# A change to a kernel

A Trainium2 kernel in raw Bass. Each change is traced through the code before it is run; then its result is given, and at the end why.

## The inputs

From the reference program:

~~~python
D_MODEL = 1024
BATCH = 1
SEQ = 256
DEPTH = 2
HEAD_DIM = 64
H_FOX = 4
H_DIFF = 4
H_STICK = 4
DIFF_V_DIM = 2 * HEAD_DIM
W_FOX = H_FOX * HEAD_DIM
W_DIFF_QK = 2 * H_DIFF * HEAD_DIM
W_DIFF = H_DIFF * DIFF_V_DIM
W_STICK = H_STICK * HEAD_DIM
N_BRANCH = 3
ROPE_THETA = 500000.0
ROPE_DIM = HEAD_DIM // 4
D_FF = 2816
CONV_WIDTH = 3
Q_BLOCK = 128
NORM_EPS = 1e-6
SPLITS = (W_FOX, W_FOX, W_FOX, W_DIFF_QK, W_DIFF_QK, W_DIFF, W_STICK, W_STICK, W_STICK, H_FOX, N_BRANCH * D_MODEL)
N_IN = 3 * W_FOX + 2 * W_DIFF_QK + W_DIFF + 3 * W_STICK + H_FOX + N_BRANCH * D_MODEL
kernel_name = "hybrid_fox_diff_stickbreaking_convffn"
_drawn_inputs = setup_inputs
def setup_inputs(seed: int = 0) -> dict:
    key = jax.random.key(seed)
    ks = jax.random.split(key, 20)
    f32 = jnp.float32
    nrm = lambda k, shp, s: jax.random.normal(k, shp, f32) * s
    return {
        'x': nrm(ks[0], (BATCH, SEQ, D_MODEL), 1.0),
        'attn_norm_g': 1.0 + nrm(ks[1], (DEPTH, D_MODEL), 0.02),
        'w_in': nrm(ks[2], (DEPTH, D_MODEL, N_IN), D_MODEL ** -0.5),
        'forget_bias': 2.0 + nrm(ks[3], (DEPTH, H_FOX), 0.5),
        'lam_q1': nrm(ks[4], (DEPTH, HEAD_DIM), 0.1),
        'lam_k1': nrm(ks[5], (DEPTH, HEAD_DIM), 0.1),
        'lam_q2': nrm(ks[6], (DEPTH, HEAD_DIM), 0.1),
        'lam_k2': nrm(ks[7], (DEPTH, HEAD_DIM), 0.1),
        'diff_subln_g': 1.0 + nrm(ks[8], (DEPTH, DIFF_V_DIM), 0.02),
        'w_br_fox': nrm(ks[9], (DEPTH, W_FOX, D_MODEL), W_FOX ** -0.5),
        'w_br_diff': nrm(ks[10], (DEPTH, W_DIFF, D_MODEL), W_DIFF ** -0.5),
        'w_br_stick': nrm(ks[11], (DEPTH, W_STICK, D_MODEL), W_STICK ** -0.5),
        'w_out': nrm(ks[12], (DEPTH, D_MODEL, D_MODEL), D_MODEL ** -0.5),
        'ffn_norm_g': 1.0 + nrm(ks[13], (DEPTH, D_MODEL), 0.02),
        'w_up': nrm(ks[14], (DEPTH, D_MODEL, 2 * D_FF), D_MODEL ** -0.5),
        'conv_w': nrm(ks[15], (DEPTH, CONV_WIDTH, 2 * D_FF), CONV_WIDTH ** -0.5),
        'conv_b': nrm(ks[16], (DEPTH, 2 * D_FF), 0.02),
        'w_down': nrm(ks[17], (DEPTH, D_FF, D_MODEL), D_FF ** -0.5),
        'final_norm_g': 1.0 + nrm(ks[18], (D_MODEL,), 0.02),
    }
def setup_inputs(seed=0):
    import zlib
    import numpy as np
    out = dict(_drawn_inputs(seed))
    spreads = {}
    factors = {'diff_subln_g': 5.201, 'ffn_norm_g': 2.912, 'conv_b': 2.925, 'final_norm_g': 2.908}
    for name, (base, spread) in spreads.items():
        noise = np.random.default_rng([zlib.crc32(name.encode()), seed]).standard_normal(out[name].shape)
        drawn = base * np.exp(spread * noise) if base else spread * noise
        out[name] = __import__('jax').numpy.asarray(drawn.astype(out[name].dtype))
    for name, factor in factors.items():
        out[name] = (out[name] * factor).astype(out[name].dtype)
    return out
~~~

## The kernel

This version passes the check below. Parts that the changes do not touch are left out, as marked.

~~~python
import math
import concourse.bass as bass
import numpy as np
from concourse import mybir
# ... lines 5 to 10 stand in the diff
P = 128
D = 1024
S = 256
DEPTH = 2
HD = 64
MT = S // P
KC = D // P
COLS = 512
PIECE = 2 * COLS
RING = 6
QKV = 3072
QKV_BLOCKS = QKV // COLS
GATE_BLOCKS = 3 * D // COLS
OUT_BLOCKS = D // COLS
D_FF = 2816
STEPS = D_FF // (2 * P)
PER_BLOCK = 4
P_GATES = PER_BLOCK * QKV_BLOCKS
P_BRANCH = P_GATES + PER_BLOCK * GATE_BLOCKS
P_OUT = P_BRANCH + PER_BLOCK * OUT_BLOCKS
P_FFN = P_OUT + PER_BLOCK * OUT_BLOCKS
PIECES = P_FFN + 6 * STEPS
# ... lines 33 to 38 stand in the diff
G_ATTN, G_FFN, WF, FBIAS, SUBLN, NOW = 0, 8, 16, 48, 52, 180
CONV = NOW
PARAMS = CONV + 16 * STEPS
LAMS = 4 * HD
O_STICK, O_DIFF, O_FOX = 0, 256, 768
LAM_INIT = [0.8 - 0.6 * math.exp(-0.3 * l) for l in range(DEPTH)]
QUARTERS = [(0, 0), (0, 1), (1, 0), (1, 1), (0, 2), (0, 3), (1, 2), (1, 3)]
TICKS = 8 * 3
# ... lines 47 to 53 stand in the diff
class Tally:
    def __init__(self, sem):
        self.sem, self.base, self.n = sem, 0, 0
    def link(self, eng, ins):
        ins.then_inc(self.sem, 1)
        self.n += 1
        eng.wait_ge(self.sem, self.base + self.n)
    def enter(self, i, per_turn):
        kept = (self.base, self.n)
        self.base, self.n = self.base + self.n + i * per_turn, 0
        return kept
    def leave(self, kept, turns, per_turn):
        assert self.n == per_turn, (self.n, per_turn)
        self.base, self.n = kept[0], kept[1] + turns * per_turn
def build(nc, x_in, stream, params, lam_rows, rope_in, g_final, out):
    def sb(name, shape, dt=F32):
        return nc.alloc_sbuf_tensor(name, shape, dt)
    def sem(name):
        return nc.alloc_semaphore(name)
# ... lines 73 to 76 left out
    a_hi = sb("a_hi", [P, KC, S], F32R)
    a_lo = sb("a_lo", [P, KC, S], F32R)
    b_hi = sb("b_hi", [P, KC, S], F32R)
    b_lo = sb("b_lo", [P, KC, S], F32R)
    qkv = sb("qkv", [P, MT, QKV])
    gates = sb("gates", [P, MT, 3 * D])
    rows = sb("rows", [P, MT, D])
# ... lines 84 to 87 left out
    wf_hi = sb("wf_hi", [P, 4 * KC], F32R)
    wf_lo = sb("wf_lo", [P, 4 * KC], F32R)
    rope = sb("rope", [P, 2, 64])
    staged = sb("staged", [P, 2, 2 * MT * P])
    turned = sb("turned", [P, 2, 4 * P])
# ... lines 93 to 109 stand in the diff
    later_bf = sb("later_bf", [P, P], BF16)
    later = sb("later", [P, P])
    tri_ones = sb("tri_ones", [P, 2 * P])
    ones_later = sb("ones_later", [P, 2 * P])
    neg_from = sb("neg_from", [P, 2 * P])
    zero_bf = sb("zero_bf", [P, COLS], BF16)
# ... lines 116 to 125 stand in the diff
        return ps[3 + 2 * (unit % 2) + c]
    raw_landed = [sem(f"raw_landed{i}") for i in range(RING)]
    landed_uses = [len(range(i, PIECES, RING)) for i in range(RING)]
# ... lines 129 to 135 stand in the diff
    lam_sums = sem("lam_sums")
    lam_exps = sem("lam_exps")
    ident_ready = sem("ident_ready")
# ... lines 139 to 145 stand in the diff
    r_row_ready = sem("r_row_ready")
    norm_hi = sem("norm_hi")
    norm_lo = sem("norm_lo")
    now_ready = sem("now_ready")
# ... lines 150 to 155 stand in the diff
    logf_ready = sem("logf_ready")
# ... lines 157 to 169 left out
    stick_exps = sem("stick_exps")
# ... lines 171 to 178 stand in the diff
    o_lo = sem("o_lo")
# ... lines 180 to 191 left out
    h_ready = sem("h_ready")
# ... lines 193 to 199 stand in the diff
    pool_step = Tally(sem("pool_step"))
# ... lines 201 to 206 left out
    block = nc.Block()
# ... lines 208 to 215 stand in the diff
                .then_inc(raw_landed[slot], 16)
        with sp.Fori(0, DEPTH) as l:
            for k in range(RING):
# ... lines 219 to 222 left out
            for k in range(PIECES % RING):
                n = PIECES - PIECES % RING + k
                load(l, n, k, l * PIECES + n + 1)
# ... lines 226 to 232 stand in the diff
    def _(pool):
        g = nc.gpsimd
        pool_step.link(pool, g.memset(ident[:], 0.0))
# ... lines 236 to 238 left out
        cut(ident[:], ALU.not_equal, 1.0, 1, -1).then_inc(ident_ready, 1)
# ... lines 240 to 246 stand in the diff
        cut(ident_bf[:], ALU.not_equal, 1.0, 1, -1)
        cut(mask_bf[:], ALU.is_ge, NEG, 1, -1)
# ... lines 249 to 253 left out
        def stage(u, unit, q_col):
            pool.wait_ge(unit_turned, unit + 1)
            dst = staged[:, u % 2, :].rearrange("p (a m n) -> p a m n", a=2, m=MT)
# ... lines 257 to 271 left out
        def keep_later(tile):
            d = diagonals(tile)
# ... lines 274 to 280 stand in the diff
            stage(SB, unit + SB, STICK + P * i).then_inc(unit_staged, 1)
# ... lines 282 to 285 left out
        def merge(l, j, m):
# ... lines 287 to 289 left out
            g.tensor_tensor(rows[:, m, j * COLS:(j + 1) * COLS], stick, fox, ALU.add).then_inc(mixed_ready, 1)
        def step_taps(l, s, par):
            pool.wait_ge(conv_done, 2 * (l * STEPS + s) + 2)
# ... lines 293 to 295 left out
        with pool.Fori(0, DEPTH) as l:
# ... lines 297 to 300 left out
            with pool.Fori(0, 2) as i:
                kept_turn = pool_step.enter(i, 4)
# ... lines 303 to 311 left out
                    step_taps(l, 2 * i + k + 1, (k + 1) % 2)
# ... lines 313 to 318 stand in the diff
        def round_piece(l, n, slot, r, free=None):
# ... lines 320 to 339 stand in the diff
                kc = 2 * i + k
# ... lines 341 to 352 stand in the diff
        def softmax_exp(l, i, u, c):
# ... lines 354 to 356 left out
            for q, (lo, hi) in enumerate(((0, P), (P, 3 * P))):
                col = 2 * c + q
                ins = a.activation(prob[:, u % 2, c, lo:hi], sc[:, lo:hi], ACT.Exp,
                                   bias=stats[:, u % 2, 0, col:col + 1],
                                   accum_out=stats[:, u % 2, 1, col:col + 1])
# ... lines 362 to 378 left out
        def round_pair(ready, value, bank, dst, i, done):
            act.wait_ge(ready, value)
            a.activation(pair(dst, i), ps[bank][:], ACT.Copy).then_inc(done, 1)
        def conv_begin(l, s, par, p):
            act.wait_ge(up_read, 4 + 2 * (STEPS * l + s) + p + 1)
            if p == 0:
                act.wait_ge(taps_ready, STEPS * l + s + 1)
            for g in range(2):
                c = 4 * (2 * p + g)
                ins = a.activation(conv[:, par, p, g, :], hidden[:, p, g, :], ACT.Identity,
                                   scale=taps[:, par, c + 2:c + 3], bias=taps[:, par, c + 3:c + 4])
            ins.then_inc(conv_begun, 1)
        def gate_tanh(l, s, par, p):
            act.wait_ge(conv_done, 4 + 2 * (STEPS * l + s) + p + 1)
            a.activation(squash[:, par, p, :], conv[:, par, p, 0, :], ACT.Tanh, scale=0.5).then_inc(tanh_done, 1)
        def round_h(l, s, par, p):
            act.wait_ge(h_ready, 2 * (STEPS * l + s) + p + 1)
            a.activation(a_hi[:, 2 * par + p, :], conv[:, par, p, 0, :], ACT.Copy).then_inc(h_hi, 1)
        def finish_step(l, s, par, j):
            if j == 0:
                gate_tanh(l, s, par, 1)
            if j == 1:
# ... lines 401 to 415 left out
                    gate_tanh(l, s, par, 0)
# ... lines 417 to 438 stand in the diff
                    B = 3 * i + b
# ... lines 440 to 447 stand in the diff
            act_step.link(act, a.activation(logf[:, 1, :], logf[:, 0, :], ACT.Abs))
# ... lines 449 to 455 stand in the diff
                        if tick == turn:
# ... lines 457 to 469 left out
                                    read_prob(k + c, u, c)
# ... lines 471 to 493 stand in the diff
                    a.activation(g, g, ACT.Tanh, scale=0.5).then_inc(gates_ready, 1)
# ... lines 495 to 499 left out
                for k in range(2, PER_BLOCK):
                    ahead(l, P_BRANCH + PER_BLOCK * j + k)
            ahead(l, P_OUT)
# ... lines 503 to 518 stand in the diff
            mlp_step(l, 0, 0, (P_FFN, 0, 0, 4))
# ... lines 520 to 522 left out
            for s in (STEPS - 2, STEPS - 1):
                mlp_step(l, s, s % 2, (P_FFN + 4 + 6 * (s - 1), 0, 0, 6))
# ... lines 525 to 533 stand in the diff
        def rest(l, n, slot):
            dve.wait_ge(hi_ready, l * PIECES + n + 1)
            v.tensor_tensor(w_lo[:, slot, :], raw[:, slot, :], w_hi[:, slot, :].bitcast(F32), ALU.subtract) \
                .then_inc(split_done, 1)
        def ahead(l, used, i=0, per=0):
# ... lines 539 to 558 stand in the diff
                kc = 2 * i + k
                ins = v.scalar_tensor_tensor(out=lo[:, kc, :], in0=ps[banks[i]][:, k * S:(k + 1) * S],
                                             scalar=now[:, gain + kc:gain + kc + 1],
                                             in1=hi[:, kc, :].bitcast(F32), op0=ALU.mult, op1=ALU.subtract)
            ins.then_inc(norm_lo, 1)
        def rest_pair(ready, value, bank, hi, lo, i, done):
            dve.wait_ge(ready, value)
            v.tensor_tensor(pair(lo, i), ps[bank][:], pair(hi, i).bitcast(F32), ALU.subtract).then_inc(done, 1)
# ... lines 567 to 581 left out
        def softmax_scale(l, i, u, c):
# ... lines 583 to 586 left out
            if u != FX and c == 1:
                dve_step.link(dve, v.tensor_scalar(r, r, lam[:, 7:8], None, ALU.mult))
                for q, (lo, hi) in enumerate(parts):
                    ins = v.scalar_tensor_tensor(out=prob[:, u % 2, 0, lo:hi], in0=prob[:, u % 2, 1, lo:hi],
# ... lines 591 to 598 left out
            else:
                dve_step.link(dve, ins)
        def subln_square(l, i):
# ... lines 602 to 619 stand in the diff
            dve.wait_ge(stick_logs, 4 * l + 2 * i + c + 1)
            v.scalar_tensor_tensor(out=prob_t[:, 0, c, :], in0=score_bank(0, c)[:, 0:384], scalar=0.0,
                                   in1=prob[:, 0, c, :], op0=ALU.max, op1=ALU.add).then_inc(stick_softplus, 1)
        def scale_hidden(l, s, par, p, piece):
            dve.wait_ge(piece_used, RING + PIECES * l + piece + 2 * p + 2)
            dve.wait_ge(r_row_ready, l + 1)
            v.tensor_tensor(hidden[:, p], ps[2 * par + p][:].rearrange("p (g t) -> p g t", g=2),
                            r_row[:].unsqueeze(1).broadcast_to([P, 2, S]), ALU.mult).then_inc(up_read, 1)
        def conv_finish(l, s, par, p):
            dve.wait_ge(conv_begun, 2 * (STEPS * l + s) + p + 1)
            for tap in (1, 0):
                back = 2 - tap
                for g in range(2):
                    c = 4 * (2 * p + g)
                    y = conv[:, par, p, g, back:S]
                    ins = v.scalar_tensor_tensor(out=y, in0=hidden[:, p, g, 0:S - back],
# ... lines 636 to 640 left out
        def gate_value(l, s, par, p):
            dve.wait_ge(tanh_done, 2 * (STEPS * l + s) + p + 1)
            t, gate, value = squash[:, par, p, :], conv[:, par, p, 0, :], conv[:, par, p, 1, :]
            dve_step.link(dve, v.scalar_tensor_tensor(out=t, in0=t, scalar=1.0, in1=gate, op0=ALU.add, op1=ALU.mult))
            v.tensor_tensor(gate, t, value, ALU.mult).then_inc(h_ready, 1)
        def rest_h(l, s, par, p):
            dve.wait_ge(h_hi, 2 * (STEPS * l + s) + p + 1)
            v.tensor_tensor(a_lo[:, 2 * par + p, :], conv[:, par, p, 0, :], a_hi[:, 2 * par + p, :].bitcast(F32),
                            ALU.subtract).then_inc(h_lo, 1)
        def finish_step(l, s, par, j):
            if j == 0:
                gate_value(l, s, par, 0)
# ... lines 653 to 669 left out
        def add_out(ready, value, bank, m, j, done):
            dve.wait_ge(ready, value)
            part = x[:, m, j * COLS:(j + 1) * COLS]
            v.scalar_tensor_tensor(out=part, in0=ps[bank][:], scalar=0.5, in1=part,
                                   op0=ALU.mult, op1=ALU.add).then_inc(done, 1)
# ... lines 675 to 694 stand in the diff
            v.tensor_tensor(wf_lo[:], now[:, WF:WF + 4 * KC], wf_hi[:].bitcast(F32), ALU.subtract) \
# ... lines 696 to 699 left out
            v.tensor_reduce(lam[:, 0:2], products, AX.X, ALU.add).then_inc(lam_sums, 1)
# ... lines 701 to 711 left out
            for m in range(MT):
                ins = v.scalar_tensor_tensor(out=logf[:, 0, 4 * m:4 * m + 4], in0=ps[OUT_BANK][:, 4 * m:4 * m + 4],
# ... lines 714 to 744 left out
            for j in range(OUT_BLOCKS):
                for m in range(MT):
# ... lines 747 to 749 left out
                    for b in range(3):
                        if m == 0:
                            dve.wait_ge(branch_ready, 6 * l + 3 * j + b + 1)
                        else:
                            dve.wait_ge(piece_used, RING + PIECES * l + P_BRANCH + PER_BLOCK * j + (1, 3, 4)[b])
                        v.scalar_tensor_tensor(out=gated[m][b], in0=gate_cols(m, j)[:, 2 - b, :], scalar=1.0,
# ... lines 756 to 766 stand in the diff
            ahead(l, P_OUT + 1)
            for i in (2, 3):
# ... lines 769 to 788 stand in the diff
                kept_turn = dve_step.enter(i, 8)
# ... lines 790 to 796 left out
            for k, (j, m) in enumerate(((0, 0), (0, 1), (1, 0), (1, 1))):
                if k < 3:
                    add_out(down_ready, 3 * l + k + 1, 4 + 2 * m + j, m, j, x_ready)
# ... lines 800 to 810 stand in the diff
        def product(out_ap, left, right, start, stop):
            (lh, ll), (rh, rl) = left, right
            t.matmul(out_ap, lh, rh, start=start, stop=False, skip_group_check=True)
            t.matmul(out_ap, lh, rl, start=False, stop=False, skip_group_check=True)
            return t.matmul(out_ap, ll, rh, start=False, stop=stop, skip_group_check=True)
        def left_of(act_pair, kc, m):
            return [z[:, kc, m * P:(m + 1) * P] for z in act_pair]
        def right_of(slot, k):
            return [z[:, slot, k * COLS:(k + 1) * COLS] for z in (w_hi, w_lo)]
        def quarter(l, n, slot, act_pair, bank, m, i):
            if m == 0:
                pe.wait_ge(split_done, RING + PIECES * l + n + 1)
            for k in range(2):
                ins = product(bank[:], left_of(act_pair, 2 * i + k, m), right_of(slot, k),
                              start=(i == 0 and k == 0), stop=(i == 3 and k == 1))
            if m == 1:
                ins.then_inc(piece_used, 1)
            elif i == 3:
                ins.then_inc(half_ready, 1)
        def turn_rows(src, i, bank, done):
            for k in range(2):
                for m in range(MT):
# ... lines 833 to 838 stand in the diff
                ins = t.transpose(ps[QK_BANK][:, b * P:(b + 1) * P], staged[:, u % 2, b * P:(b + 1) * P], ident[:])
# ... lines 840 to 843 left out
        def add(out_ap, left, right, start=False, stop=False):
            return t.matmul(out_ap, left, right, start=start, stop=stop, skip_group_check=True)
# ... lines 846 to 925 left out
        def up(l, s, par, slots, piece):
            for j in range(4):
                if j % 2 == 0:
                    pe.wait_ge(up_read, 2 * (STEPS * l + s) + j // 2 + 1)
                pe.wait_ge(split_done, RING + PIECES * l + piece + j + 1)
                chunk(l, s, par, j, range(KC), slots[j]).then_inc(piece_used, 1)
        def spread_factor(l):
            pe.wait_ge(r_ready, 2 * l + 2)
# ... lines 934 to 937 left out
        def first_up(l, n2, slots):
            for j in range(4):
                pe.wait_ge(split_done, RING + PIECES * l + P_FFN + j + 1)
                for i in range(2):
# ... lines 942 to 947 stand in the diff
                        pe.wait_ge(norm_lo, 4 * n2 + i + 1)
                    last = chunk(l, 0, 0, j, (2 * i, 2 * i + 1), slots[j])
                last.then_inc(piece_used, 1)
                if j == 1:
                    spread_factor(l)
        def down(l, s, par, slots, piece, final=False):
# ... lines 954 to 978 stand in the diff
                    for m, i in QUARTERS:
                        if i == 0:
# ... lines 981 to 993 stand in the diff
                for tick in range(TICKS):
                    for u, (first, score, third, value) in enumerate(UNIT_TICKS):
# ... lines 996 to 1003 left out
                    b = tick // 8
# ... lines 1005 to 1011 stand in the diff
            pe.wait_ge(diff_ready, 2 * l + 2)
            turn_rows(o_all, 1, O_BANKS[1], o_turned)
            turn_rows(o_all, 2, O_BANKS[2], o_turned)
            pe.wait_ge(out_read, UNITS * (l + 1))
            turn_rows(o_all, 3, O_BANKS[3], o_turned)
            for j in range(OUT_BLOCKS):
# ... lines 1018 to 1024 stand in the diff
            for half in range(2):
                for j in range(OUT_BLOCKS):
                    for m in range(MT):
# ... lines 1028 to 1035 left out
                        for i in (2 * half, 2 * half + 1):
                            if j == 0 and m == 0:
# ... lines 1038 to 1044 stand in the diff
                add(ps[4 + b][:], zero_bf[:, 0:P], zero_bf[:], start=True)
            with pe.Fori(0, 4) as turn:
# ... lines 1047 to 1082 left out
    conv = np.concatenate([conv_w, conv_b[None]], axis=0)
    conv = conv.reshape(4, 2, STEPS, 2, P).transpose(4, 2, 3, 1, 0).reshape(P, 16 * STEPS)
# ... lines 1085 to 1116 left out
~~~

## The check

Each version is built for the chip and then run in the instruction-level simulator with its race detector on. The run must end, and the outputs must be finite and agree with the reference within bounds. A version can fail by a data race, a semaphore race, a deadlock, NaN or inf, wrong values, a read of memory that it has not written, or a refusal by the build. The simulator fills memory that was never written with NaN and refuses most reads of bytes that still belong to an earlier tile.

## Change 1, to the kernel above

~~~diff
--- before.py
+++ after.py
@@ -5,6 +5,7 @@
 F32 = mybir.dt.float32
 F32R = mybir.dt.float32r
 BF16 = mybir.dt.bfloat16
+I32 = mybir.dt.int32
 ALU = mybir.AluOpType
 ACT = mybir.ActivationFunctionType
 AX = mybir.AxisListType
@@ -33,6 +34,7 @@
 HALVES = QKV_BLOCKS + GATE_BLOCKS + OUT_BLOCKS
 EPS = 1e-6
 NEG = -1e30
+READ_AT_START = 6
 UNITS = 8
 STICK, FOX, DIFF = 0, 256, 1536
 V_STICK, V_FOX, V_DIFF = 1024, 1280, 2560
@@ -47,7 +49,7 @@
 D0, D1, SB, FX = range(4)
 UNIT_TICKS = [(2, 4, 8, 10), (7, 9, 13, 15), (11, 13, 17, 20), (15, 17, 21, 23)]
 SUBLN_TICK = 18
-IN_TURN = 2 * 4 + 2 + 6
+IN_TURN = 2 * 4 + 2 + 3 + 10
 SOFT = {D0: 0, D1: 1, FX: 2}
 TURNS = {D0: 0, D1: 1, FX: 2}
 SPLIT_TICKS = [3, 5, 7, 9, 11, 13, 15, 17, 19, 21, 23, 24]
@@ -93,17 +95,16 @@
     prob = sb("prob", [P, 2, 2, 384])
     prob_t = rows[:, :, 0:768].rearrange("p u (c n) -> p u c n", c=2)
     square = rows[:, :, 768:D]
+    f_row = square[0:4, 1, :]
     decay = sb("decay", [P, 2, 3 * P])
     logf = sb("logf", [P, 3, 8])
     stats = sb("stats", [P, 2, 3, 4])
-    norm = sb("norm", [P, 5, 8])
-    rinv = sb("rinv", [P, 8])
+    norm = sb("norm", [P, 4, 4])
     r_tok = sb("r_tok", [P, 4])
     r_row = sb("r_row", [P, S])
     lam_in = sb("lam_in", [P, DEPTH, LAMS])
     lam_first = sb("lam_first", [P, DEPTH, 2])
     lam = sb("lam", [P, 8])
-    eps = sb("eps", [P, 2])
     ident = sb("ident", [P, P])
     ident_bf = sb("ident_bf", [P, P], BF16)
     mask_bf = sb("mask_bf", [P, P], BF16)
@@ -116,10 +117,12 @@
     conv = gates[:, 0, 0:2048].rearrange("p (s c g t) -> p s c g t", s=2, c=2, g=2)
     squash = gates[:, 1, 0:1024].rearrange("p (s c t) -> p s c t", s=2, c=2)
     g_fin = gates[:, 1, 2048:3072]
+    unused = (gates[:, 1, 1024:2048], gates[:, 0, 2048:3072])
     hidden = gates[:, 0, 2048:3072].rearrange("p (c g t) -> p c g t", c=2, g=2)
     gated = [[qkv[:, m, b * COLS:(b + 1) * COLS] for b in range(3)] for m in range(MT)]
     ps = [nc.alloc_psum_tensor(f"bank{b}", [P, COLS], F32) for b in range(8)]
     QK_BANK, OUT_BANK = 2, 7
+    QKV_BANKS = ((0, 1), (6, 7), (4, 5))
     ATTN_BANKS, FFN_BANKS = (2, 3, 4, 5), (6, 7, 4, 5)
     O_BANKS, MIXED_BANKS = (2, 3, 4, 7), (0, 1, 4, 5)
     def score_bank(unit, c):
@@ -129,7 +132,7 @@
     hi_ready = sem("hi_ready")
     split_done = sem("split_done")
     piece_used = sem("piece_used")
-    x_loaded = sem("x_loaded")
+    x_loaded = [sem(f"x_loaded{j}") for j in range(2)]
     params_loaded = sem("params_loaded")
     g_loaded = sem("g_loaded")
     consts_ready = sem("consts_ready")
@@ -139,7 +142,6 @@
     x_ready = sem("x_ready")
     mix_added = sem("mix_added")
     squares_ready = sem("squares_ready")
-    guess_ready = sem("guess_ready")
     x_turned = sem("x_turned")
     r_ready = sem("r_ready")
     r_spread = sem("r_spread")
@@ -150,6 +152,8 @@
     half_ready = sem("half_ready")
     block_read = sem("block_read")
     wf_ready = sem("wf_ready")
+    f_summed = sem("f_summed")
+    f_copied = sem("f_copied")
     f_ready = sem("f_ready")
     f_biased = sem("f_biased")
     f_logs = sem("f_logs")
@@ -171,8 +175,6 @@
     decay_ready = sem("decay_ready")
     unit_done = sem("unit_done")
     out_read = sem("out_read")
-    subln_squares = sem("subln_squares")
-    subln_guess = sem("subln_guess")
     diff_ready = sem("diff_ready")
     o_turned = sem("o_turned")
     o_hi = sem("o_hi")
@@ -193,7 +195,9 @@
     h_hi = sem("h_hi")
     h_lo = sem("h_lo")
     down_ready = sem("down_ready")
-    y_ready = sem("y_ready")
+    xg_ready = sem("xg_ready")
+    r_last = sem("r_last")
+    y_ready = [sem(f"y_ready{m}") for m in range(MT)]
     y_stored = sem("y_stored")
     act_step = Tally(sem("act_step"))
     dve_step = Tally(sem("dve_step"))
@@ -208,8 +212,10 @@
     block.__enter__()
     @block.sync
     def _(sp):
-        sp.dma_start(x[:, 0, :], x_in[0:P, :]).then_inc(x_loaded, 16)
-        sp.dma_start(x[:, 1, :], x_in[P:S, :]).then_inc(x_loaded, 16)
+        for j in range(2):
+            sp.dma_start(x[:, :, j * COLS:(j + 1) * COLS],
+                         x_in.rearrange("(m p) n -> p m n", p=P)[:, :, j * COLS:(j + 1) * COLS]) \
+                .then_inc(x_loaded[j], 16)
         def load(l, n, slot, free):
             sp.wait_ge(split_done, free)
             sp.dma_start(raw[:, slot, :], stream[bass.ds(l * PIECES + n, 1)].rearrange("a p n -> (a p) n")) \
@@ -226,7 +232,7 @@
         sp.wait_ge(mix_added, 4 * DEPTH)
         sp.dma_start(g_fin, g_final.partition_broadcast(P)).then_inc(g_loaded, 16)
         for m in range(MT):
-            sp.wait_ge(y_ready, m + 1)
+            sp.wait_ge(y_ready[m], 1)
             sp.dma_start(out[m * P:(m + 1) * P, :], rows[:, m, :]).then_inc(y_stored, 16)
         sp.wait_ge(y_stored, 16 * MT)
     @block.gpsimd
@@ -240,7 +246,7 @@
         for l in range(DEPTH):
             g.memset(lam_first[:, l, 0:1], -LAM_INIT[l])
             g.memset(lam_first[:, l, 1:2], 1.0 - LAM_INIT[l])
-        for tile, value in ((eps, EPS), (ident_bf, 0.0), (mask_bf, 0.0), (later_bf, 0.0), (later, 1.0),
+        for tile, value in ((ident_bf, 0.0), (mask_bf, 0.0), (later_bf, 0.0), (later, 1.0),
                             (tri_ones, 1.0), (ones_later, 1.0), (neg_from, -1.0), (zero_bf, 0.0)):
             last = g.memset(tile[:], value)
         pool_step.link(pool, last)
@@ -274,7 +280,7 @@
             return g.tensor_tensor(d, d, later[:].unsqueeze(1).broadcast_to([P, 2, P]), ALU.mult)
         def attention_turn(l, i):
             unit = UNITS * l + 4 * i
-            pool.wait_ge(block_read, 2 + 2 * ((QKV_BLOCKS + GATE_BLOCKS) * l + QKV_BLOCKS))
+            pool.wait_ge(block_read, READ_AT_START + 2 * ((QKV_BLOCKS + GATE_BLOCKS) * l + QKV_BLOCKS))
             for u in (D0, D1):
                 pool_step.link(pool, stage(u, unit + u, DIFF + 2 * P * i + P * u))
                 rotate(u).then_inc(unit_staged, 1)
@@ -313,6 +319,13 @@
             for s in (STEPS - 2, STEPS - 1):
                 step_taps(l, s, s % 2)
             pool_step.leave(kept, DEPTH, per_layer)
+        pool.wait_ge(g_loaded, 16)
+        for j in range(2):
+            cols = slice(j * COLS, (j + 1) * COLS)
+            pool.wait_ge(x_ready, 4 * DEPTH + 2 * j + 2)
+            for m in range(MT):
+                ins = g.tensor_tensor(rows[:, m, cols], x[:, m, cols], g_fin[:, cols], ALU.mult)
+        ins.then_inc(xg_ready, 1)
     @block.scalar
     def _(act):
         a = nc.scalar
@@ -320,20 +333,19 @@
             act.wait_ge(raw_landed[slot], 16 * (l * landed_uses[slot] + r + 1))
             act.wait_ge(piece_used, l * PIECES + n + 1 if free is None else free)
             a.activation(w_hi[:, slot, :], raw[:, slot, :], ACT.Copy).then_inc(hi_ready, 1)
+        def first_piece(l, k):
+            before = PIECES - PIECES % RING + k - (0 if k < PIECES % RING else RING)
+            round_piece(l, k, k, 0, free=RING + l * PIECES - (PIECES - before - 1))
         def ahead(l, used, i=0, per=0):
             n = used + RING
             if n < PIECES:
                 round_piece(l, n + i * per, n % RING, n // RING + i * (per // RING))
-        def norm_stats(n, ready, value):
+        def norm_stats(j, ready, value):
             act.wait_ge(ready, value)
             for m in range(MT):
-                last = a.activation(rows[:, m, :], x[:, m, :], ACT.Square, accum_out=norm[:, 0, m:m + 1])
+                last = a.activation(unused[j][:, m * COLS:(m + 1) * COLS], x[:, m, j * COLS:(j + 1) * COLS], ACT.Square,
+                                    accum_out=norm[:, 0, MT * j + m:MT * j + m + 1])
             last.then_inc(squares_ready, 1)
-        def norm_guess(n):
-            act.wait_ge(squares_ready, n + 1)
-            act_step.link(act, a.activation(norm[:, 2, 0:MT], norm[:, 0, 0:MT], ACT.Ln, bias=eps[:, 0:1],
-                                            scale=1.0 / D))
-            a.activation(norm[:, 3, 0:MT], norm[:, 2, 0:MT], ACT.Exp, scale=-0.5).then_inc(guess_ready, 1)
         def norm_round(n, i, banks, dst, gain):
             act.wait_ge(x_turned, 4 * n + i + 1)
             for k in range(2):
@@ -341,12 +353,12 @@
                 ins = a.activation(dst[:, kc, :], ps[banks[i]][:, k * S:(k + 1) * S], ACT.Copy,
                                    scale=now[:, gain + kc:gain + kc + 1])
             ins.then_inc(norm_hi, 1)
-        def read_block(l, b, m, piece, dst, factor):
+        def read_block(l, b, m, bank, piece, dst, factor):
             if m == 0:
                 act.wait_ge(half_ready, HALVES * l + b + 1)
             else:
                 act.wait_ge(piece_used, RING + PIECES * l + piece + PER_BLOCK)
-            a.activation(dst, ps[m][:], ACT.Copy, scale=r_tok[:, factor + m:factor + m + 1]).then_inc(block_read, 1)
+            a.activation(dst, ps[bank][:], ACT.Copy, scale=r_tok[:, factor + m:factor + m + 1]).then_inc(block_read, 1)
         def read_turned(unit, u):
             act.wait_ge(unit_turned, 2 + unit + 1)
             a.activation(turned[:, u % 2, :], ps[QK_BANK][:], ACT.Copy).then_inc(turned_ready, 1)
@@ -417,22 +429,25 @@
         act.dma_start(all_params[:], params).then_inc(params_loaded, 16)
         act.dma_start(rope[:], rope_in).then_inc(params_loaded, 16)
         act.dma_start(lam_in[:], lam_rows.partition_broadcast(P)).then_inc(params_loaded, 16)
-        act.sem_inc(block_read, 2)
+        act.sem_inc(block_read, READ_AT_START)
         with act.Fori(0, DEPTH) as l:
-            per_layer = 1 + 2 + 2 * 5 + 1
+            per_layer = 2 + 2 * 4
             kept = act_step.enter(l, per_layer)
             n1, n2 = 2 * l, 2 * l + 1
+            first_piece(l, 0)
+            first_piece(l, 1)
+            act.wait_ge(now_ready, l + 1)
+            norm_round(n1, 0, ATTN_BANKS, a_hi, G_ATTN)
+            norm_round(n1, 1, ATTN_BANKS, a_hi, G_ATTN)
+            norm_stats(0, x_ready, 4 * l + 2)
+            first_piece(l, 2)
+            norm_round(n1, 2, ATTN_BANKS, a_hi, G_ATTN)
+            norm_round(n1, 3, ATTN_BANKS, a_hi, G_ATTN)
+            first_piece(l, 3)
+            norm_stats(1, x_ready, 4 * l + 4)
+            first_piece(l, 4)
+            first_piece(l, 5)
             a.preload_act_table_set("natural_log_exp_and_others")
-            round_piece(l, 0, 0, 0, free=l * PIECES + RING)
-            act.wait_ge(now_ready, l + 1)
-            for k in range(4):
-                norm_round(n1, k, ATTN_BANKS, a_hi, G_ATTN)
-                if k < 3:
-                    round_piece(l, k + 1, k + 1, 0, free=l * PIECES + RING)
-            norm_stats(n1, x_ready, 4 * l + 4)
-            round_piece(l, 4, 4, 0, free=l * PIECES + RING)
-            norm_guess(n1)
-            round_piece(l, 5, 5, 0, free=l * PIECES + RING)
             act.wait_ge(r_ready, n1 + 1)
             with act.Fori(0, 2) as i:
                 for b in range(3):
@@ -440,8 +455,11 @@
                     for j in range(PER_BLOCK):
                         ahead(l, PER_BLOCK * b + j, i, 3 * PER_BLOCK)
                         if j >= 2:
-                            read_block(l, B, j - 2, PER_BLOCK * B, qkv[:, j - 2, bass.ds(B * COLS, COLS)],
+                            m = j - 2
+                            read_block(l, B, m, QKV_BANKS[b][m], PER_BLOCK * B, qkv[:, m, bass.ds(B * COLS, COLS)],
                                        2 if b == 0 else 0)
+            act.wait_ge(f_summed, l + 1)
+            a.activation(f_row[:], ps[OUT_BANK][0:4, 0:S], ACT.Copy).then_inc(f_copied, 1)
             act.wait_ge(lam_sums, l + 1)
             a.activation(lam[:, 2:4], lam[:, 0:2], ACT.Exp).then_inc(lam_exps, 1)
             act.wait_ge(f_biased, l + 1)
@@ -449,7 +467,7 @@
             act_step.link(act, a.activation(logf[:, 1, :], logf[:, 1, :], ACT.Exp, scale=-1.0))
             a.activation(logf[:, 1, :], logf[:, 1, :], ACT.Ln, bias=1.0).then_inc(f_logs, 1)
             with act.Fori(0, 2) as i:
-                kept_turn = act_step.enter(i, 5)
+                kept_turn = act_step.enter(i, 4)
                 unit = UNITS * l + 4 * i
                 for tick in range(TICKS + 1):
                     for u, (turn, score, third, values) in enumerate(UNIT_TICKS):
@@ -471,23 +489,17 @@
                         if tick == values:
                             col = (O_DIFF + 2 * P * i, O_DIFF + 2 * P * i + P, O_STICK + P * i, O_FOX + P * i)[u]
                             read_out(unit + u, col)
-                    if tick == SUBLN_TICK:
-                        act.wait_ge(subln_squares, 2 * l + i + 1)
-                        act_step.link(act, a.activation(norm[:, 2, 0:4], norm[:, 0, 0:4], ACT.Ln,
-                                                        bias=eps[:, 0:1], scale=1.0 / (2 * HD)))
-                        a.activation(norm[:, 3, 0:4], norm[:, 2, 0:4], ACT.Exp, scale=-0.5) \
-                            .then_inc(subln_guess, 1)
                     if tick % 8 in (6, 0) and tick:
                         b, m = (tick - 1) // 8, int(tick % 8 == 0)
                         B = QKV_BLOCKS + 3 * i + b
-                        read_block(l, B, m, PER_BLOCK * B, gates[:, m, bass.ds((3 * i + b) * COLS, COLS)], 0)
+                        read_block(l, B, m, m, PER_BLOCK * B, gates[:, m, bass.ds((3 * i + b) * COLS, COLS)], 0)
                     for j in range(3 * PER_BLOCK):
                         if SPLIT_TICKS[j] == tick:
                             ahead(l, P_GATES + j, i, 3 * PER_BLOCK)
-                act_step.leave(kept_turn, 2, 5)
-            a.preload_act_table_set("exp_and_others")
+                act_step.leave(kept_turn, 2, 4)
             for i in range(4):
                 round_pair(o_turned, 4 * l + i + 1, O_BANKS[i], b_hi, i, o_hi)
+            a.preload_act_table_set("exp_and_others")
             for j in range(OUT_BLOCKS):
                 for m in range(MT):
                     g = gate_cols(m, j)
@@ -503,16 +515,15 @@
             ahead(l, P_OUT + 1)
             for i in (2, 3):
                 round_pair(mixed_turned, 4 * l + i + 1, 2 + i, a_hi, i, mixed_hi)
-            for k in range(2, 7):
+            for k in range(2, 6):
                 ahead(l, P_OUT + k)
-                if k >= 5:
-                    norm_round(n2, k - 5, FFN_BANKS, b_hi, G_FFN)
+            norm_stats(0, mix_added, 4 * l + 2)
+            norm_round(n2, 0, FFN_BANKS, b_hi, G_FFN)
+            norm_round(n2, 1, FFN_BANKS, b_hi, G_FFN)
+            ahead(l, P_OUT + 6)
             norm_round(n2, 2, FFN_BANKS, b_hi, G_FFN)
             norm_round(n2, 3, FFN_BANKS, b_hi, G_FFN)
-            norm_stats(n2, mix_added, 4 * l + 4)
-            a.preload_act_table_set("natural_log_exp_and_others")
-            norm_guess(n2)
-            a.preload_act_table_set("exp_and_others")
+            norm_stats(1, mix_added, 4 * l + 4)
             ahead(l, P_OUT + 7)
             act.wait_ge(r_spread, l + 1)
             a.activation(r_row[:], ps[6][:, 0:S], ACT.Copy).then_inc(r_row_ready, 1)
@@ -525,9 +536,11 @@
             for j in range(3):
                 finish_step(l, STEPS - 1, (STEPS - 1) % 2, j)
             act_step.leave(kept, DEPTH, per_layer)
-        a.preload_act_table_set("natural_log_exp_and_others")
-        norm_stats(2 * DEPTH, x_ready, 4 * DEPTH + 4)
-        norm_guess(2 * DEPTH)
+        norm_stats(0, x_ready, 4 * DEPTH + 2)
+        norm_stats(1, x_ready, 4 * DEPTH + 4)
+        act.wait_ge(r_last, 1)
+        act.wait_ge(xg_ready, 1)
+        a.activation(rows[:, 0, :], rows[:, 0, :], ACT.Copy, scale=norm[:, 2, 0:1]).then_inc(y_ready[0], 1)
     @block.vector
     def _(dve):
         v = nc.vector
@@ -539,20 +552,27 @@
             n = used + RING
             if n < PIECES:
                 rest(l, n + i * per, n % RING)
-        def newton(cols):
-            guess, mean, t = norm[:, 3, 0:cols], norm[:, 1, 0:cols], norm[:, 4, 0:cols]
-            dve_step.link(dve, v.tensor_tensor(t, guess, guess, ALU.mult))
-            dve_step.link(dve, v.tensor_tensor(t, t, mean, ALU.mult))
-            dve_step.link(dve, v.tensor_scalar(t, t, -0.5, 1.5, ALU.mult, ALU.add))
-            dve_step.link(dve, v.tensor_tensor(rinv[:, 0:cols], guess, t, ALU.mult))
+        def inverse_root(cols):
+            mean, y, t = norm[:, 1, 0:cols], norm[:, 2, 0:cols], norm[:, 3, 0:cols]
+            dve_step.link(dve, v.tensor_scalar(y.bitcast(I32), mean.bitcast(I32), -0.5, float(0x5F3759DF),
+                                               ALU.mult, ALU.add))
+            for _ in range(3):
+                dve_step.link(dve, v.tensor_tensor(t, y, mean, ALU.mult))
+                dve_step.link(dve, v.scalar_tensor_tensor(out=t, in0=t, scalar=-0.5, in1=y, op0=ALU.mult, op1=ALU.mult))
+                last = v.scalar_tensor_tensor(out=y, in0=t, scalar=1.5, in1=y, op0=ALU.add, op1=ALU.mult)
+                if _ < 2:
+                    dve_step.link(dve, last)
+            return last
         def norm_factor(n):
-            dve.wait_ge(squares_ready, n + 1)
-            dve_step.link(dve, v.tensor_scalar(norm[:, 1, 0:MT], norm[:, 0, 0:MT], 1.0 / D, EPS, ALU.mult, ALU.add))
-            dve.wait_ge(guess_ready, n + 1)
-            newton(MT)
-        def keep_factor():
-            v.tensor_copy(r_tok[:, 0:MT], rinv[:, 0:MT])
-            v.tensor_scalar(r_tok[:, MT:2 * MT], rinv[:, 0:MT], HD ** -0.5, None, ALU.mult).then_inc(r_ready, 1)
+            dve.wait_ge(squares_ready, 2 * n + 2)
+            mean = norm[:, 1, 0:MT]
+            dve_step.link(dve, v.tensor_tensor(mean, norm[:, 0, 0:MT], norm[:, 0, MT:2 * MT], ALU.add))
+            dve_step.link(dve, v.tensor_scalar(mean, mean, 1.0 / D, EPS, ALU.mult, ALU.add))
+            return inverse_root(MT)
+        def keep_factor(n):
+            dve_step.link(dve, norm_factor(n))
+            v.tensor_copy(r_tok[:, 0:MT], norm[:, 2, 0:MT])
+            v.tensor_scalar(r_tok[:, MT:2 * MT], norm[:, 2, 0:MT], HD ** -0.5, None, ALU.mult).then_inc(r_ready, 1)
         def norm_rest(n, i, banks, hi, lo, gain):
             dve.wait_ge(norm_hi, 4 * n + i + 1)
             for k in range(2):
@@ -602,18 +622,15 @@
             dve.wait_ge(out_read, UNITS * l + 4 * i + D1 + 1)
             both = o_all[:, :, bass.ds(O_DIFF + 2 * P * i, 2 * P)]
             dve_step.link(dve, v.tensor_tensor(square, both, both, ALU.mult))
-            v.tensor_reduce(norm[:, 0, 0:4].rearrange("p (m h) -> p m h", m=MT),
-                            square.rearrange("p m (h n) -> p m h n", h=2), AX.X, ALU.add).then_inc(subln_squares, 1)
+            dve_step.link(dve, v.tensor_reduce(norm[:, 0, :].rearrange("p (m h) -> p m h", m=MT),
+                                               square.rearrange("p m (h n) -> p m h n", h=2), AX.X, ALU.add))
         def subln_scale(l, i):
-            dve.wait_ge(subln_squares, 2 * l + i + 1)
-            dve_step.link(dve, v.tensor_scalar(norm[:, 1, 0:4], norm[:, 0, 0:4], 1.0 / (2 * HD), EPS,
-                                               ALU.mult, ALU.add))
-            dve.wait_ge(subln_guess, 2 * l + i + 1)
-            newton(4)
+            dve_step.link(dve, v.tensor_scalar(norm[:, 1, :], norm[:, 0, :], 1.0 / (2 * HD), EPS, ALU.mult, ALU.add))
+            dve_step.link(dve, inverse_root(4))
             for m in range(MT):
                 for h in range(2):
                     o = o_all[:, m, bass.ds(O_DIFF + 2 * P * i + P * h, P)]
-                    ins = v.scalar_tensor_tensor(out=o, in0=o, scalar=rinv[:, 2 * m + h:2 * m + h + 1],
+                    ins = v.scalar_tensor_tensor(out=o, in0=o, scalar=norm[:, 2, 2 * m + h:2 * m + h + 1],
                                                  in1=now[:, SUBLN:SUBLN + P], op0=ALU.mult, op1=ALU.mult)
             ins.then_inc(diff_ready, 1)
         def softplus(l, i, c):
@@ -675,20 +692,23 @@
         dve.sem_inc(split_done, RING)
         dve.sem_inc(conv_done, 4)
         dve.sem_inc(up_read, 4)
-        dve.wait_ge(x_loaded, 16 * MT)
-        dve.sem_inc(x_ready, 4)
+        for j in range(2):
+            dve.wait_ge(x_loaded[j], 16)
+            dve.sem_inc(x_ready, 2)
         with dve.Fori(0, DEPTH) as l:
             n1, n2 = 2 * l, 2 * l + 1
-            per_layer = 5 + 4 + 2 * IN_TURN + 5 + 2 * 2 * STEPS
+            per_layer = 12 + 4 + 2 * IN_TURN + 12 + 2 * 2 * STEPS
             kept = dve_step.enter(l, per_layer)
             dve.wait_ge(now_ready, l + 1)
+            norm_rest(n1, 0, ATTN_BANKS, a_hi, a_lo, G_ATTN)
             rest(l, 0, 0)
-            for i in range(4):
-                norm_rest(n1, i, ATTN_BANKS, a_hi, a_lo, G_ATTN)
-                if i < 3:
-                    rest(l, i + 1, i + 1)
-            norm_factor(n1)
-            keep_factor()
+            norm_rest(n1, 1, ATTN_BANKS, a_hi, a_lo, G_ATTN)
+            rest(l, 1, 1)
+            norm_rest(n1, 2, ATTN_BANKS, a_hi, a_lo, G_ATTN)
+            rest(l, 2, 2)
+            norm_rest(n1, 3, ATTN_BANKS, a_hi, a_lo, G_ATTN)
+            rest(l, 3, 3)
+            keep_factor(n1)
             rest(l, 4, 4)
             rest(l, 5, 5)
             dve_step.link(dve, v.tensor_copy(wf_hi[:], now[:, WF:WF + 4 * KC]))
@@ -756,11 +776,11 @@
                                                in1=ps[2 + 3 * m + b][:], op0=ALU.add, op1=ALU.mult) \
                             .then_inc(branch_read, 1)
                     if m == 0:
-                        ahead(l, P_BRANCH + PER_BLOCK * j)
-                        ahead(l, P_BRANCH + PER_BLOCK * j + 1)
                         if j == 1:
                             for i in range(2):
                                 rest_pair(mixed_hi, 4 * l + i + 1, i, a_hi, a_lo, i, mixed_lo)
+                        ahead(l, P_BRANCH + PER_BLOCK * j)
+                        ahead(l, P_BRANCH + PER_BLOCK * j + 1)
                 for k in range(2, PER_BLOCK):
                     ahead(l, P_BRANCH + PER_BLOCK * j + k)
             ahead(l, P_OUT)
@@ -769,20 +789,20 @@
                 rest_pair(mixed_hi, 4 * l + i + 1, 2 + i, a_hi, a_lo, i, mixed_lo)
             out_half = HALVES * l + QKV_BLOCKS + GATE_BLOCKS
             out_used = RING + PIECES * l + P_OUT
-            for k in (2, 3, 4):
-                ahead(l, P_OUT + k)
+            ahead(l, P_OUT + 2)
+            ahead(l, P_OUT + 3)
             add_out(half_ready, out_half + 1, 0, 0, 0, mix_added)
             add_out(piece_used, out_used + 6, 1, 1, 0, mix_added)
+            ahead(l, P_OUT + 4)
             ahead(l, P_OUT + 5)
+            add_out(half_ready, out_half + 2, 2, 0, 1, mix_added)
             norm_rest(n2, 0, FFN_BANKS, b_hi, b_lo, G_FFN)
-            ahead(l, P_OUT + 6)
-            add_out(half_ready, out_half + 2, 2, 0, 1, mix_added)
+            add_out(piece_used, out_used + 8, 3, 1, 1, mix_added)
             norm_rest(n2, 1, FFN_BANKS, b_hi, b_lo, G_FFN)
-            add_out(piece_used, out_used + 8, 3, 1, 1, mix_added)
             norm_rest(n2, 2, FFN_BANKS, b_hi, b_lo, G_FFN)
             norm_rest(n2, 3, FFN_BANKS, b_hi, b_lo, G_FFN)
-            norm_factor(n2)
-            keep_factor()
+            ahead(l, P_OUT + 6)
+            keep_factor(n2)
             ahead(l, P_OUT + 7)
             mlp_step(l, 0, 0, (P_FFN, 0, 0, 4))
             with dve.Fori(0, 4) as i:
@@ -800,11 +820,10 @@
                 else:
                     add_out(piece_used, RING + PIECES * (l + 1), 4 + 2 * m + j, m, j, x_ready)
             dve_step.leave(kept, DEPTH, per_layer)
-        norm_factor(2 * DEPTH)
-        dve.wait_ge(g_loaded, 16)
-        for m in range(MT):
-            v.scalar_tensor_tensor(out=rows[:, m, :], in0=x[:, m, :], scalar=rinv[:, m:m + 1], in1=g_fin,
-                                   op0=ALU.mult, op1=ALU.mult).then_inc(y_ready, 1)
+        norm_factor(2 * DEPTH).then_inc(r_last, 1)
+        dve.wait_ge(r_last, 1)
+        dve.wait_ge(xg_ready, 1)
+        v.tensor_scalar(rows[:, 1, :], rows[:, 1, :], norm[:, 2, 1:2], None, ALU.mult).then_inc(y_ready[1], 1)
     @block.tensor
     def _(pe):
         t = nc.tensor
@@ -833,6 +852,10 @@
                     ins = t.transpose(ps[bank][:, k * S + m * P:k * S + (m + 1) * P],
                                       src[:, m, (2 * i + k) * P:(2 * i + k + 1) * P], ident[:])
             ins.then_inc(done, 1)
+        def turn_x(ready, value, pairs, banks):
+            pe.wait_ge(ready, value)
+            for i in pairs:
+                turn_rows(x, i, banks[i], x_turned)
         def turn_unit(unit, u):
             pe.wait_ge(unit_staged, unit + 1)
             for b in range(4):
@@ -942,6 +965,8 @@
                     if j == 0:
                         pe.wait_ge(norm_lo, 4 * n2 + i + 1)
                     chunk(l, 0, 0, j, (2 * i, 2 * i + 1), slots[j])
+                if j == 0:
+                    turn_x(mix_added, 4 * l + 4, (2, 3), FFN_BANKS)
             for j in range(4):
                 for i in (2, 3):
                     if j == 0:
@@ -954,25 +979,26 @@
             for p in range(2):
                 pe.wait_ge(h_lo, 2 * (STEPS * l + s) + p + 1)
                 pe.wait_ge(split_done, RING + PIECES * l + piece + p + 1)
+                ending = final and p == 1
                 for k, (j, m) in enumerate(((0, 0), (0, 1), (1, 0), (1, 1))):
+                    if ending and k == 3:
+                        turn_x(x_ready, 4 * (l + 1) + 2, (0, 1), ATTN_BANKS)
                     ins = product(ps[4 + 2 * m + j][:], left_of((a_hi, a_lo), 2 * par + p, m),
-                                  right_of(slots[p], j), start=False, stop=final and p == 1)
-                    if final and p == 1 and k < 3:
+                                  right_of(slots[p], j), start=False, stop=ending)
+                    if ending and k < 3:
                         ins.then_inc(down_ready, 1)
                 ins.then_inc(piece_used, 1)
+            if final:
+                turn_x(x_ready, 4 * (l + 1) + 4, (2, 3), ATTN_BANKS)
         def slots_from(n, count):
             return [(n + k) % RING for k in range(count)]
-        def turn_x(ready, value, pairs, banks):
-            pe.wait_ge(ready, value)
-            for i in pairs:
-                turn_rows(x, i, banks[i], x_turned)
         pe.sem_inc(piece_used, RING)
         pe.sem_inc(unit_turned, 2)
         pe.wait_ge(ident_ready, 1)
+        turn_x(x_ready, 2, (0, 1), ATTN_BANKS)
+        turn_x(x_ready, 4, (2, 3), ATTN_BANKS)
         with pe.Fori(0, DEPTH) as l:
             n1, n2 = 2 * l, 2 * l + 1
-            turn_x(x_ready, 4 * l + 2, (0, 1), ATTN_BANKS)
-            turn_x(x_ready, 4 * l + 4, (2, 3), ATTN_BANKS)
             with pe.Fori(0, 2) as turn:
                 for b in range(3):
                     B = 3 * turn + b
@@ -981,13 +1007,18 @@
                             pe.wait_ge(block_read, 2 * ((QKV_BLOCKS + GATE_BLOCKS) * l + B) + m + 1)
                         if m == 0 and b == 0:
                             pe.wait_ge(norm_lo, 4 * n1 + i + 1)
-                        quarter(l, PER_BLOCK * B + i, (PER_BLOCK * b + i) % RING, (a_hi, a_lo), ps[m], m, i)
+                        quarter(l, PER_BLOCK * B + i, (PER_BLOCK * b + i) % RING, (a_hi, a_lo), ps[QKV_BANKS[b][m]],
+                                m, i)
             pe.wait_ge(wf_ready, l + 1)
+            pe.wait_ge(block_read, READ_AT_START + 2 * ((QKV_BLOCKS + GATE_BLOCKS) * l + QKV_BLOCKS - 1))
+            for kc in range(KC):
+                ins = product(ps[OUT_BANK][0:4, 0:S], [z[:, 4 * kc:4 * kc + 4] for z in (wf_hi, wf_lo)],
+                              [z[:, kc, :] for z in (a_hi, a_lo)], start=(kc == 0), stop=(kc == KC - 1))
+            ins.then_inc(f_summed, 1)
+            pe.wait_ge(f_copied, l + 1)
             for m in range(MT):
-                for kc in range(KC):
-                    ins = product(ps[OUT_BANK][:, 4 * m:4 * m + 4], left_of((a_hi, a_lo), kc, m),
-                                  [z[:, 4 * kc:4 * kc + 4] for z in (wf_hi, wf_lo)],
-                                  start=(kc == 0), stop=(kc == KC - 1))
+                ins = add(ps[OUT_BANK][:, 4 * m:4 * m + 4], f_row[:, m * P:(m + 1) * P], ident[0:4, 0:4],
+                          start=True, stop=True)
             ins.then_inc(f_ready, 1)
             pe.wait_ge(consts_ready, 1)
             with pe.Fori(0, 2) as turn:
@@ -1005,7 +1036,7 @@
                     m, i = QUARTERS[tick % 8]
                     B = 3 * turn + b
                     if i == 0:
-                        pe.wait_ge(block_read, 2 * ((QKV_BLOCKS + GATE_BLOCKS) * l + QKV_BLOCKS + B) + m + 1)
+                        pe.wait_ge(block_read, 4 + 2 * ((QKV_BLOCKS + GATE_BLOCKS) * l + QKV_BLOCKS + B) + m + 1)
                     quarter(l, P_GATES + PER_BLOCK * B + i, (PER_BLOCK * b + i) % RING, (a_hi, a_lo), ps[m], m, i)
             pe.wait_ge(out_read, UNITS * l + 4 + SB + 1)
             turn_rows(o_all, 0, O_BANKS[0], o_turned)
@@ -1018,7 +1049,7 @@
                 for k, (m, i) in enumerate(QUARTERS):
                     if j == 1 and k == 4:
                         pe.wait_ge(mixed_ready, 4 * l + 2)
-                        pe.wait_ge(block_read, 2 + 2 * (QKV_BLOCKS + GATE_BLOCKS) * (l + 1))
+                        pe.wait_ge(block_read, READ_AT_START + 2 * (QKV_BLOCKS + GATE_BLOCKS) * (l + 1))
                         for pair_ in (0, 1):
                             turn_rows(rows, pair_, MIXED_BANKS[pair_], mixed_turned)
                     branch(l, j, m, i)
@@ -1038,7 +1069,6 @@
                                 pe.wait_ge(mixed_lo, 4 * l + i + 1)
                             n = P_OUT + 4 * half + 2 * j + i % 2
                             quarter(l, n, n % RING, (a_hi, a_lo), ps[2 * j + m], m, i)
-            turn_x(mix_added, 4 * l + 4, (2, 3), FFN_BANKS)
             first_up(l, n2, slots_from(P_FFN, 4))
             pe.wait_ge(r_row_ready, l + 1)
             for b in range(4):
~~~

### Trace

1. Hunks in order.
 - Constants: I32; READ_AT_START=6; IN_TURN 16 to 23.
 - Buffers: `f_row` aliases `rows[0:4,1,768:1024]`; `norm` becomes [P,4,4]; `rinv` and `eps` go; `unused` aliases two regions of `gates`; QKV_BANKS (0,1),(6,7),(4,5).
 - Semaphores: x_loaded and y_ready are split; f_summed, f_copied, xg_ready, r_last are added; the guess and subln semaphores go.
 - SP: x is loaded by column half. Pool: new block_read threshold and a final product with g_fin.
 - ACT: `first_piece`, half-wise `norm_stats`, bank argument, `f_row` copy, guesses removed, new order at the layer start.
 - DVE: `inverse_root`, subln links, order changes, final scale.
 - PE: `turn_x` moved into `first_up` and `down`, QKV banks, f computed transposed.

2. Tally counts. `inverse_root` links once, then 3+3+2, so 9. `norm_factor` adds 2 (11) and `keep_factor` links the returned instruction (12), matching the two 12s. Subln: square 2, scale 1+9+1, total 13; IN_TURN=8+2+3+10=23 agrees. ACT keeps 2 log links and loses one per turn and one per norm: 2+2*4. All asserts hold.

3. `inverse_root` values. The int32 view of mean is scaled by -0.5 and 0x5F3759DF is added, in fp32 as the Trainium skill's VectorE page says of integer operands. Rounding near 1.6e9 costs about a hundred units of the last place in the seed, negligible. `t=y*mean; t=(-0.5t)*y; y=(t+1.5)*y` is Newton; three rounds take 3.4% to below fp32 resolution. Each step is linked, so no stale read.

4. block_read. ACT starts it at 6 and adds one per read, 24 per layer. PE waits `2*(12l+B)+m+1` for block B, which is the read of block B-3, the previous user of that bank pair. l=0, B=0..2: 1..6, met by the start. B=3,m=0: 7, the first read. B=5,m=1: 12, the read of block 2, m=1. Gates wait 4+2*(..+B)+m+1, the read of the preceding block. The f product waits 6+2*(12l+5): ten reads, the last being block 4, m=1, bank 7. Pool waits for all twelve before staging, so score banks 3..6 are free. These close.

5. f path. PE writes `ps[7][0:4,0:256]`, ACT copies it to `f_row` after f_summed, PE waits f_copied and multiplies by `ident[0:4,0:4]` into columns 0:4 and 4:8. The second `start=True` clears bits and not data, as the PSUM page states. `f_row`'s earlier content (layer 0's mixed rows) was read by PE before mixed_turned, which ACT awaits. `subln_square` rewrites it after DVE has read the f_ready result. For deadlock: lam_exps already followed ACT's QKV loop, and f_summed needs only QKV and wf_ready, so no cycle appears.

6. `unused`. `unused[1]` is the very region of `hidden`. At mid layer ACT writes it after mix_added; the gates there were consumed before mixed_turned 4l+4. `scale_hidden` waits r_row_ready, incremented by ACT afterwards. At the next layer start x_ready lies after the last conv, which ACT waited for through conv_done. `unused[0]` meets neither `squash` (0:1024) nor `g_fin` (2048:3072). Closed.

7. `first_piece`. PIECES=130, 130%6=4. k=0..3 give before=126..129; k=4,5 give 124,125. For l=1, k=0, free=6+130-3=133, which is piece 126 consumed; k=1 gives 134; k=3 gives 136. l=0 thresholds are at most 6. Slots agree. Importantly, k=0 and 1 no longer wait for pieces 128 and 129, whereas the old `free=l*PIECES+RING` (136) waited for all.

8. `turn_x` in `first_up`. Banks 4,5 last held mixed transposes, read before mixed_lo. PE first waits norm_lo 4*n2+1 and +2; DVE's `norm_rest` 0 and 1 need no later PE work beyond the out quarters. mix_added reaches 4l+4 between them. No cycle.

9. `turn_x` in the final `down`, layer 0. Products k=0,1,2 of p=1 are issued with down_ready; DVE adds (0,0),(0,1), x_ready reaches 4+2=6, and PE passes `turn_x(x_ready, 4 * (l + 1) + 2, (0, 1), ATTN_BANKS)`. Banks 2,3 belonged to step 9's up and are free. Banks 4,5 are written only after x_ready 8, when all down sums were read. Banks close, and the wait cannot hang.

10. Operands of the same place: what does x_turned release? The k=3 product comes after these transposes and reads `left_of((a_hi, a_lo), 2 * par + p, m)`. The last step is s=10, whose ACT and DVE halves use `(STEPS - 1) % 2` = 0, so with p=1, m=1 it reads `a_hi[:, 1, 128:256]`, written there by `round_h`. x_turned is incremented by pair 0's last transpose, before that product.

11. ACT at l=1: `first_piece(1,0)` and `(1,1)` need 133 and 134, both met before the final down pieces 128 and 129 are done. Then now_ready 2, then `norm_round(n1, 0, ATTN_BANKS, a_hi, G_ATTN)` waits x_turned 4*2+1=9, which is pair 0, and writes `a_hi[:,0,:]` and `a_hi[:,1,:]`. The second covers what the k=3 product still reads. piece_used 136, the signal that this product ended, is awaited by ACT only in `first_piece(l, 3)`, after all four norm_rounds.

12. Could another wait order it? `norm_stats` with x_ready stands after norm_round 0 and 1. Pair 1's x_turned 10 also precedes k=3 on PE. DVE's a_lo write is safe: its add_out k=3 waits `RING + PIECES * (l + 1)` before `norm_rest`. now_ready remains too; its producer is in left-out lines. Readers of `now` in layer 0 ended long before (norm_rest of n2, subln), and Pool's own `conv_done` wait in the last `step_taps` already lies beyond them, so nothing printed calls for waiting on the last product there. On the printed lines the ACT write of `a_hi[:,1]` and the PE read are unordered.

13. End of kernel. Pool multiplies x by g_fin after g_loaded and x_ready 10 and 12, SBUF only; ACT scales rows 0 and DVE rows 1 after xg_ready and r_last; SP waits each y_ready. `norm[:,2]` is complete at r_last. At the last layer no norm_round follows, so the overlap of step 11 occurs once, from layer 0 to layer 1.

14. Weighing. Counts, banks, f path and final scaling close. The fault is the early transposition of x: x_turned lets ACT overwrite `a_hi[:,1,:]` with the next layer's input while the last down product has yet to read it. The race detector should report an SBUF write-after-read conflict between ScalarE and TensorE. The remaining doubt is whether the unseen now_ready producer waits for the last x_ready.

Verdict before the run: it fails with a data race (chance of passing: 27 in 100).

### Result

The version failed with a data race.

~~~text
RaceCondition: Single-core race (core 0)
WRITE(a_hi) without proper synchronization with prior op READ(a_hi) which is PE instruction #2371, but this WRITE is only synchronized with PE instructions through #2365.
Prior Instruction I-5223 :  PE Matmult out=[dt.float32@bank7_set:[[512, 128], [1, 512]]] in=[dt.float32r@w_lo_set+3584:[[6144, 128], [1, 512]], dt.float32r@a_hi_set+384:[[2048, 128], [1, 128]]] start_tensor_calc=False stop_tensor_calc=False tile_size=(128, 128) tile_position=(0, 0) 
Current Instruction I-590 : ACT Activation out=[dt.float32r@a_hi_set+256:[[2048, 128], [1, 256]]] in=[dt.float32@bank2_set+256:[[512, 128], [1, 256]], 0, dt.float32@now_set+1:[[180, 128], [1, 1]], 0] func=ActivationFunctionType.Copy  update:S[norm_hi]++1
~~~

## Trying a fix

Steps 10 to 12 found it: PE #2371 (I-5223), into bank7 from a_hi+384 and w_lo+3584, is the k=3 product. ACT I-590 writes a_hi+256 from bank2, released by x_turned and ordered only through #2365. ACT must also await piece_used 136, which keeps the early transposes.

~~~diff
--- before.py
+++ after.py
@@ -438,4 +438,5 @@
             first_piece(l, 1)
             act.wait_ge(now_ready, l + 1)
+            act.wait_ge(piece_used, RING + PIECES * l)
             norm_round(n1, 0, ATTN_BANKS, a_hi, G_ATTN)
             norm_round(n1, 1, ATTN_BANKS, a_hi, G_ATTN)
~~~

At l=0 the wait asks for 6, which PE supplies at its start. At l=1 it asks for 136, raised by the last matmul of the k=3 product, so every earlier read of a_hi is ordered too. That product needs x_ready 6 from DVE and nothing further from ACT, so no cycle arises. DVE already waits for 136 before writing a_lo. No Tally changes. The remaining risk is a fault in layer 1 or the final scaling that the race hid. Chance of passing: 84 in 100.

The patched version passed the check.

The pass confirms that ordering ACT behind piece_used 136 removes the race, and that no second fault lay hidden under it in this check; the patched version was not run on a chip. It cures the fault. `turn_x` keeps its early place, and `first_piece` 0 and 1 keep their lower thresholds; given up is the overlap with the end of the last product of all that ACT issues after the new wait: the roundings of pairs 0 and 1, `norm_stats(0, x_ready, 4 * l + 2)` and `first_piece(l, 2)`. Moving the whole `turn_x` call for pairs 0 and 1 behind k=3 would be another place, untested; pair 0 alone could not move, since `norm_round` counts x_turned and pair 1's increment would then release the rounding of pair 0.

## Why change 1 failed

Deciding rule: a semaphore orders only the work up to its increment (message and code). Before the change two things protected these lines: `turn_x` stood at the layer head, after the last product on PE, and ACT's first `round_piece` waited for 136.

A chip is exposed too: the Trainium skill's overview says engines run in parallel and order only through semaphores. Corruption there was not run.

The trace in hindsight. The forecast was right, by the right cause. Step 10 decided it by naming plane 1, columns 128:256, and step 11 supplied the thresholds. Recounted: PIECES 130, free 133 to 136, links 9, 11 and 12, IN_TURN 23, and the block_read waits all agree. Step 12 left open the producer of now_ready, in left-out lines; the result settles that doubt, since the message shows no order on PE past #2365. The pass of the patched version, with its single added wait, bears out steps 10 to 12.

To carry over. When transposes that release a semaphore are moved ahead of a product, list the buffers that the released engine writes next and check that the delayed product does not still read them; check too whether a loosened wait elsewhere, here the 136 lowered to 133, had been the other guard.
